# A change to a kernel

A Trainium2 kernel in raw Bass. Each change is traced through the code before it is run; then its result is given, and at the end why.

## The inputs

From the reference program:

~~~python
D_MODEL = 1024
BATCH = 1
SEQ = 256
DEPTH = 1
NORM_EPS = 1e-6
L2_EPS = 1e-6
ROPE_THETA = 500000.0
NEG_INF = -1e30
GDN_HEADS = 8
GDN_DK = 128
GDN_DV = 128
GDN_CONV = 4
GDN_CHUNK = 64
NSA_HEADS = 8
NSA_GROUPS = 2
NSA_REP = NSA_HEADS // NSA_GROUPS
NSA_DK = 128
NSA_DV = 128
ROT_DIM = NSA_DK // 4
CMP_LEN = 32
CMP_STRIDE = 16
SEL_LEN = 64
SEL_TOPK = 16
WINDOW = 512
Q_BLOCK = 128
SEL_FORCE = 1e4
MEM_LEN = 256
XATTN_HEADS = 4
XATTN_DH = 128
N_EXPERTS = 32
TOP_K = 4
D_EXPERT = D_MODEL
SWIGLU_LIMIT = 7.0
SWIGLU_ALPHA = 1.702
MOE_BLOCK = 256
IN_WIDTHS = (
    GDN_HEADS * GDN_DK,
    GDN_HEADS * GDN_DK,
    GDN_HEADS * GDN_DV,
    GDN_HEADS * GDN_DV,
    GDN_HEADS,
    GDN_HEADS,
    NSA_HEADS * NSA_DK,
    NSA_GROUPS * NSA_DK,
    NSA_GROUPS * NSA_DV,
    NSA_GROUPS * NSA_DK,
    NSA_GROUPS * NSA_DV,
    NSA_GROUPS * NSA_DK,
    NSA_GROUPS * NSA_DV,
    NSA_HEADS * 3,
    D_MODEL,
    D_MODEL,
)
D_IN = sum(IN_WIDTHS)
~~~

The reference program's inputs, by name, type and shape:

~~~text
x: float32 [1, 256, 1024]
mem: float32 [1, 256, 1024]
attn_norm_g: float32 [1, 1024]
w_in: float32 [1, 1024, 8744]
gdn_conv_w: float32 [1, 4, 3072]
gdn_a_log: float32 [1, 8]
gdn_dt_bias: float32 [1, 8]
gdn_norm_g: float32 [1, 128]
cmp_pe_k: float32 [1, 32, 128]
cmp_w1_k: float32 [1, 4096, 128]
cmp_w2_k: float32 [1, 128, 128]
cmp_pe_v: float32 [1, 32, 128]
cmp_w1_v: float32 [1, 4096, 128]
cmp_w2_v: float32 [1, 128, 128]
w_branch_a: float32 [1, 1024, 1024]
w_branch_b: float32 [1, 1024, 1024]
w_mix_out: float32 [1, 1024, 1024]
xattn_norm_g: float32 [1, 1024]
mem_norm_g: float32 [1, 1024]
xattn_w_q: float32 [1, 1024, 512]
xattn_w_kv: float32 [1, 1024, 1024]
xattn_w_o: float32 [1, 512, 1024]
ffn_norm_g: float32 [1, 1024]
router_w: float32 [1, 1024, 32]
router_b: float32 [1, 32]
w_gate_up: float32 [1, 32, 1024, 2048]
b_gate_up: float32 [1, 32, 2048]
w_down: float32 [1, 32, 1024, 1024]
b_down: float32 [1, 32, 1024]
final_norm_g: float32 [1024]
~~~

## The kernel

This version passes the check below. Parts that the changes do not touch are left out, as marked.

~~~python
import math
import numpy as np
import concourse.bass as bass
from concourse import mybir
from contextlib import ExitStack
P = 128
D = 1024
KT = D // P
SEQ = 256
TT = SEQ // P
HEADS = 8
GROUPS = 2
REP = HEADS // GROUPS
DH = 128
CONV = 4
ROT = 32
CMP_LEN, CMP_STRIDE = 32, 16
NCMP = (SEQ - CMP_LEN) // CMP_STRIDE + 1
XH = 4
NE = 32
TOPK = 4
CAP = 64
# ... lines 23 to 28 stand in the diff
C_NQ = C_B + 2 * HEADS
C_KC = C_NQ + D
KV = GROUPS * DH
C_VC, C_KS, C_VS, C_KW, C_VW = (C_KC + KV * i for i in range(1, 6))
# ... lines 33 to 40 stand in the diff
K_EPS = K_SEL + NE
NK = K_EPS + 1
R_ROT, R_COS, R_SIN = 0, ROT, ROT + SEQ
NR = ROT + 2 * SEQ
SLOT = 256
RING = 4
def constants():
    c = np.zeros((P, NK), np.float32)
    j, i = np.meshgrid(np.arange(P), np.arange(P), indexing="ij")
    c[:, K_ID:K_ID + P] = j == i
    c[:, K_TRIU:K_TRIU + P] = j <= i
    c[:, K_STRICT:K_STRICT + P] = j < i
# ... lines 53 to 61 stand in the diff
        c[:, K_CMPA + t * NCMP:K_CMPA + (t + 1) * NCMP] = np.where(ok, 0, NEG)
        c[:, K_CMPM + t * NCMP:K_CMPM + (t + 1) * NCMP] = ok
    c[:, K_E:K_E + NE] = np.arange(NE)
    c[:, K_SEL:K_SEL + NE] = np.arange(P)[:, None] % NE == np.arange(NE)
    c[:, K_EPS] = EPS
    r = np.zeros((ROT, NR), np.float32)
    half = ROT // 2
    for m in range(half):
        r[m + half, R_ROT + m] = -1
        r[m, R_ROT + m + half] = 1
    freq = np.exp(np.float32(-math.log(500000.0)) * np.arange(half, dtype=np.float32) * np.float32(2.0 / ROT))
# ... lines 73 to 79 stand in the diff
    def cols(w, c0, k=KT, n=SLOT):
        return w[:, c0:c0 + n].rearrange("(k p) n -> p k n", p=P)
    w_in = a["w_in"]
# ... lines 83 to 86 left out
    N_LOOP = len(chunks)
    N_MB = len(chunks)
    chunks += [cols(w_in, C_MB + c) for c in range(0, D, SLOT)]
    N_VS = len(chunks)
# ... lines 91 to 107 left out
    N_END = len(chunks)
    ctx = ExitStack()
    with ctx:
        def sb(name, shape, dt=f32):
            return ctx.enter_context(nc.sbuf_tensor(name, shape, dt))
        def sem(name):
            return ctx.enter_context(nc.semaphore(name))
        EXPERT = KT * 2 * D + KT * D
        early = sb("early", [P, EXPERT])
        at = {"early": 0, "mid": 0}
        def part(region, name, *dims, rows=P):
# ... lines 119 to 127 left out
        def E(*dims, rows=P):
            return part(early, "early", *dims, rows=rows)
        X = sb("X", [P, TT, D])
        hT = sb("hT", [P, KT, SEQ])
        C = sb("C", [P, NK])
        R = sb("R", [ROT, NR])
        ring = sb("ring", [P, RING, KT * SLOT])
        big = sb("big", [P, 32, SEQ])
        mb = sb("mb", [P, KT, SEQ])
        xkT = sb("xkT", [P, XH, SEQ])
# ... lines 138 to 150 stand in the diff
        OA = EXPERT - HEADS * SEQ
        rowsA, rowsB, memx, Xn = E(P), E(P), E(TT, D), E(TT, D)
        mT = E(KT, SEQ)
        cT = E(3 * HEADS, SEQ)
        assert at["early"] == CT_END
        raw = E(2, 2, SEQ + CONV - 1)
        cy, csg = E(2, 2 * SEQ), E(2, 2 * SEQ)
        GB = E(2, SEQ, rows=HEADS)
# ... lines 159 to 175 stand in the diff
        oaT = E(HEADS, SEQ)
# ... lines 177 to 183 left out
        S = [E(REP, SEQ) for _ in range(2)]
# ... lines 185 to 202 left out
        names = """c_in rope_in rows_in x_in mem_in wba_in ab_in w2_in rt_in gbrow_in bias_in fg_in out_out
# ... lines 204 to 211 stand in the diff
        lg_mm lg_sub lg_exp lg_ok rk_mm pass_ok prep_ok
# ... lines 213 to 215 left out
        ring_in = [sem(f"ring_in{i}") for i in range(RING)]
        gu_in = [sem(f"gu_in{k}") for k in range(KT)]
# ... lines 218 to 223 stand in the diff
        one = C[:, K_ONES:K_ONES + 1]
        def gain(n):
            return colsA[:, CONV * 24 + 8 * n:CONV * 24 + 8 * n + 8]
        def rw(slot):
            return ring[:, slot, :].rearrange("p (k n) -> p k n", k=KT)
# ... lines 229 to 239 left out
        bselb = M(CAP)
# ... lines 241 to 250 stand in the diff
        at["rt"] = 0
# ... lines 252 to 261 left out
        wg = early[:, 0:KT * 2 * D].rearrange("p (k n) -> p k n", k=KT)
        wd = early[:, KT * 2 * D:EXPERT].rearrange("p (k n) -> p k n", k=KT)
# ... lines 264 to 273 left out
        @block.sync
# ... lines 275 to 315 stand in the diff
                    sp.dma_start(wg[:, k, :], a["w_gate_up"][bass.ds(e, 1), k * P:(k + 1) * P, :].rearrange("o p n -> (o p) n")).then_inc(gu_in[k], 16)
                for k in range(KT):
                    sp.wait_ge(s["dn_used"], n * KT + (k + 1 - KT))
                    sp.dma_start(wd[:, k, :], a["w_down"][bass.ds(e, 1), k * P:(k + 1) * P, :].rearrange("o p n -> (o p) n")).then_inc(dn_in[k], 16)
# ... lines 320 to 336 left out
        def _(pe):
            def mm(out, lhsT, rhs, start=True, stop=True):
                return pe.matmul(out, lhsT, rhs, start=start, stop=stop)
            def tr(out, in_):
                n = in_.shape[0]
                return pe.transpose(out, in_, C[0:n, K_ID:K_ID + n])
            def norm_T(n):
                src = x3n if n == 3 else Xn if n < 2 else x2n
# ... lines 345 to 364 left out
            def chunk(slot, nth, turn, src, tok=False, tiles=2, half=None, kt=KT):
                bank = PB[slot % 2]
                if half in (None, 0):
                    pe.wait_ge(ring_in[slot], nth)
                    pe.wait_ge(s["proj_taken"], turn)
                w = rw(slot) if kt == KT else ring[:, slot, 0:kt * SLOT].rearrange("p (k n) -> p k n", k=kt)
                for i in range(2):
                    if half is not None and i != half:
                        continue
                    for k in range(kt):
                        if tok:
                            last = mm(bank[:, i * SLOT:(i + 1) * SLOT], src[:, k, i * P:(i + 1) * P], w[:, k, :], k == 0, k == kt - 1)
                        else:
                            last = mm(bank[:, i * SEQ:(i + 1) * SEQ], w[:, k, i * P:(i + 1) * P], src[:, k, :], k == 0, k == kt - 1)
                if half in (None, 1):
                    last.then_inc(s["proj_done"], 1)
# ... lines 381 to 388 left out
            for q in range(4):
# ... lines 390 to 462 stand in the diff
                chunk_n(n, hT, tok=True)
            for n in range(N_XKV, N_W1):
                chunk_n(n, mT, tok=n >= N_XKV + 2)
            for v in range(2):
                for l in range(CMP_LEN):
                    n = N_W1 + 2 * v + l // 16
                    if l % 16 == 0:
                        pe.wait_ge(ring_in[n % RING], 16 * (n // RING + 1))
                        if l == 0:
                            pe.wait_ge(s["proj_taken"], n + 1)
# ... lines 473 to 484 left out
            for r in range(6):
                if r >= 2:
                    pe.wait_ge(s["rope_ok"], r - 1)
                src = big[0:ROT, 8 + 2 * r:10 + 2 * r, :] if r < 4 else big[0:ROT, 20 + 2 * (r - 4):22 + 2 * (r - 4), :]
# ... lines 489 to 648 left out
        def _(act):
            def fn(out, in_, f=ACT.Copy, **kw):
                return act.activation(out, in_, f, **kw)
            def norm(n, src, junk):
# ... lines 653 to 667 stand in the diff
            act.drain()
            fn(g1[:, 3, :], g1[:, 2, :], ACT.Ln, bias=one[0:HEADS, :]).then_inc(s["sp_exp"], 1)
            act.wait_ge(s["gc_ok"], 1)
            fn(TP[:, 2, :], g1[:, 0, :], ACT.Exp)
# ... lines 672 to 679 stand in the diff
                    act.wait_ge(s["conv_ok"], 4 * it + (j + 1))
# ... lines 681 to 727 stand in the diff
                fn(vtok[:, n - N_VS, :, :].rearrange("p a b -> p (a b)"), PB[n % 2]).then_inc(s["proj_taken"], 1)
            for n in range(N_XKV, N_W1):
                act.wait_ge(s["proj_done"], n + 1)
                i = n - N_XKV
                if i < 2:
                    fn(xkT[:, 2 * i:2 * i + 2, :].rearrange("p a b -> p (a b)"), PB[n % 2]).then_inc(s["proj_taken"], 1)
                else:
                    fn(xv[:, :, (i - 2) * SLOT:(i - 1) * SLOT], PB[n % 2].rearrange("p (a b) -> p a b", b=SLOT)).then_inc(s["proj_taken"], 1)
# ... lines 736 to 741 stand in the diff
            act.wait_ge(s["cs_max"], 1)
            fn(sc, sc, ACT.Exp).then_inc(s["cs_exp"], 1)
# ... lines 744 to 787 left out
            act.wait_ge(s["proj_taken"], N_END + 2)
            norm(3, X, x3n)
            act.wait_ge(s["lg_sub"], 1)
            fn(gate, lw, ACT.Exp).then_inc(s["lg_exp"], 1)
            def experts(t):
                act.wait_ge(s["pgt_mm"], t + 1)
                fn(PGT.rearrange("p a b c -> p (a b c)"), PB[2]).then_inc(s["pgt_ok"], 1)
                for e in range(2):
                    act.wait_ge(s["act_g"], 2 * t + (e + 1))
                    fn(sg, gg, ACT.Sigmoid, scale=ALPHA).then_inc(s["act_s"], 1)
                    act.wait_ge(s["ht_mm"], 2 * t + (e + 1))
# ... lines 799 to 804 stand in the diff
            many = act.value_load(npass[0:1, 0:1], min_val=0, max_val=SEQ)
# ... lines 806 to 811 left out
        def _(dve):
            dr = dve.drain
            def tt(out, a0, a1, op):
                return dve.tensor_tensor(out, a0, a1, op)
            def ts(out, a0, s1, op, s2=None, op2=None):
                return dve.tensor_scalar(out, a0, s1, s2, op) if op2 is None else dve.tensor_scalar(out, a0, s1, s2, op, op2)
            def stt(out, a0, sc_, a1, op, op2):
                return dve.scalar_tensor_tensor(out, a0, sc_, a1, op, op2)
            def bc(v, n):
# ... lines 821 to 828 stand in the diff
                    last = ts(dst[:, t, :], src[:, t, :], stat[:, n, 2, t:t + 1], ALU.mult)
# ... lines 830 to 876 left out
            scale_rows(1, memx, Xn)
# ... lines 878 to 926 stand in the diff
                    win = big[:, 16 + 2 * v + g, :].rearrange("p (m b) -> p b m", b=CMP_STRIDE)
# ... lines 928 to 935 left out
            stt(flat2(oaT), flat2(oaT), colsB[:, 2 * CMP_LEN:2 * CMP_LEN + 1], flat2(zs), ALU.mult, ALU.mult).then_inc(s["z_ok"], 1)
# ... lines 937 to 942 left out
            for r in range(6):
                i = 8 + 2 * r if r < 4 else 20 + 2 * (r - 4)
                src = big[0:ROT, i:i + 2, :]
# ... lines 946 to 958 left out
            r1, r2 = small[:, 32:48], small[:, 48:64]
# ... lines 960 to 976 left out
            def maxima(i):
# ... lines 978 to 983 left out
                src = psum[:, o:o + REP * w].rearrange("p (a b) -> p a b", b=w)
# ... lines 985 to 1135 left out
            last.then_inc(s["fin_ok"], 1)
        @block.gpsimd
# ... lines 1138 to 1143 stand in the diff
                for j in range(RING):
# ... lines 1145 to 1163 stand in the diff
            pool.tensor_copy(bspl, btmp)
            pool.drain()
            tt(btmp, btmp, bspl, ALU.subtract)
            pool.drain()
            pool.tensor_copy(bmid, btmp)
            pool.drain()
            tt(btmp, btmp, bmid, ALU.subtract)
            pool.drain()
            pool.tensor_copy(bspl[NE:2 * NE, :], bmid[NE:2 * NE, :])
            pool.drain()
            pool.tensor_copy(bspl[2 * NE:3 * NE, :], btmp[2 * NE:3 * NE, :]).then_inc(s["prep_ok"], 1)
# ... lines 1175 to 1179 left out
def kernel(**inputs):
# ... lines 1181 to 1183 left out
    arrays = {}
# ... lines 1185 to 1191 stand in the diff
    r = run_bass_kernel_spmd(nc, [{"in_" + n: v for n, v in arrays.items()}], core_ids=[0])
    return r.results[0]["out"]
~~~

## The check

Each version is built for the chip and then run in the instruction-level simulator with its race detector on. The run must end, and the outputs must be finite and agree with the reference within bounds. A version can fail by a data race, a semaphore race, a deadlock, NaN or inf, wrong values, a read of memory that it has not written, or a refusal by the build. The simulator fills memory that was never written with NaN and refuses most reads of bytes that still belong to an earlier tile. The race detector takes semaphore waits and drains, with what follows from them, as order. Queue order serves between TensorE's matmuls and transposes, except in the row-tile case below; on another engine it does not order a compute instruction's write after an earlier compute instruction's read, whatever the distance. It also counts as data races, when nothing orders them, two engines on one PSUM bank and 32-partition quadrant, reads included; two matmuls from different row tiles of one tiling mode into one bank and quadrant; and two Pool instructions in which different Q7 cores both read or both write the same 16 partitions, the cores being counted from each operand's start partition. A wait on an engine's compute instruction covers its earlier compute instructions. Most reads of SBUF or PSUM bytes last written under another tensor's name are refused, padding included.

## Change 1, to the kernel above

~~~diff
--- before.py
+++ after.py
@@ -23,6 +23,7 @@
 EPS = 1e-6
 NEG = -1e30
 LIMIT, ALPHA = 7.0, 1.702
+FILL = (3, 5)
 LEVELS = 7
 SCALE = DH ** -0.5
 C_B = 4 * D
@@ -33,8 +34,7 @@
 C_NG = C_KC + 6 * KV
 C_MA = C_NG + 3 * HEADS
 C_MB = C_MA + D
-K_ID, K_TRIU, K_STRICT, K_ONES, K_ZERO, K_CAUSAL, K_IOTA, K_LEVEL = (P * i for i in range(8))
-K_CMPA = K_LEVEL + LEVELS * P
+K_ID, K_TRIU, K_STRICT, K_ONES, K_ZERO, K_CAUSAL, K_IOTA, K_CMPA = (P * i for i in range(8))
 K_CMPM = K_CMPA + TT * NCMP
 K_E = K_CMPM + TT * NCMP
 K_SEL = K_E + NE
@@ -53,9 +53,10 @@
     c[:, K_ONES:K_ONES + P] = 1
     c[:, K_CAUSAL:K_CAUSAL + P] = np.where(i <= j, 0, NEG)
     c[:, K_IOTA:K_IOTA + P] = i % CAP
+    lv = np.zeros((P, LEVELS * P), np.float32)
     for n in range(LEVELS):
         s = 1 << n
-        c[:, K_LEVEL + n * P:K_LEVEL + (n + 1) * P] = (j // (2 * s) == i // (2 * s)) & (j // s % 2 == 0) & (i // s % 2 == 1)
+        lv[:, n * P:(n + 1) * P] = (j // (2 * s) == i // (2 * s)) & (j // s % 2 == 0) & (i // s % 2 == 1)
     for t in range(TT):
         q = t * P + np.arange(P)[:, None]
         ok = np.arange(NCMP)[None] * CMP_STRIDE + CMP_LEN - 1 <= q
@@ -73,7 +74,7 @@
     ang = np.arange(SEQ, dtype=np.float32)[None] * freq[:, None].astype(np.float32)
     r[:, R_COS:R_COS + SEQ] = np.tile(np.cos(ang), (2, 1))
     r[:, R_SIN:R_SIN + SEQ] = np.tile(np.sin(ang), (2, 1))
-    return c, r
+    return c, lv, r
 def build(nc, a, dbg=None):
     f32, bf16, i32 = mybir.dt.float32, mybir.dt.bfloat16, mybir.dt.int32
     ALU, ACT, AX = mybir.AluOpType, mybir.ActivationFunctionType, mybir.AxisListType
@@ -138,13 +139,17 @@
         xv = sb("xv", [P, TT, XH * DH])
         colsA = sb("colsA", [P, P])
         colsB = sb("colsB", [P, 2 * CMP_LEN + 1])
-        w_ba = sb("w_ba", [P, KT, 2 * HEADS])
-        w_ng = sb("w_ng", [P, KT, 3 * HEADS])
+        bspl = sb("bspl", [3 * NE, 3 * D], bf16)[:, :]
         w_rt = sb("w_rt", [P, KT, NE])
         TK = sb("TK", [P, 4, TT, HEADS])
         gates = sb("gates", [P, TT, 3 * HEADS])
         stat = sb("stat", [P, 5, 3, TT])
         small = sb("small", [P, 96])
+        levels = mb[:, :, :].rearrange("p a b -> p (a b)")[:, 0:LEVELS * P]
+        eG = xkT[:, :, :].rearrange("p a b -> p (a b)").rearrange("p (h n) -> p h n", n=P)
+        xvf = xv[:, :, :].rearrange("p a b -> p (a b)")
+        w_ba = xvf[:, 0:KT * 2 * HEADS].rearrange("p (k n) -> p k n", k=KT)
+        w_ng = xvf[:, KT * 2 * HEADS:KT * 5 * HEADS].rearrange("p (k n) -> p k n", k=KT)
         STAGE = 2 * P + 2 * TT * D
         MT_END = STAGE + KT * SEQ
         CT_END = MT_END + 3 * HEADS * SEQ
@@ -159,17 +164,17 @@
         TP = E(4, SEQ, rows=HEADS)
         g1 = E(4, SEQ, rows=HEADS)
         abias = E(4, rows=HEADS)
-        gates_end = at["early"]
         at["early"] = 0
-        sqq, sqk, vst, lnq, lnk = (E(2 * SEQ) for _ in range(5))
-        qn, kn = E(2, TT, P), E(2, TT, P)
-        vb, qd = E(4, P), E(2, P)
+        EDm, EDB = E(HEADS, TT, P), E(HEADS, TT, P)
         assert at["early"] <= STAGE
         at["early"] = CT_END
-        dd, EDm, QKm, AT, LT, M1s, Tm, Um = (E(4, P) for _ in range(8))
-        kd, eG, S1, vn = E(4, P), E(2, P), E(2, P), E(2, P)
-        u, wT, sqo, lno = LT, M1s, dd, Tm
-        at["early"] = max(at["early"], gates_end)
+        QKm, AT, kd, vb, Um = ([E(4, P) for _ in range(2)] for _ in range(5))
+        qd = [E(2, P) for _ in range(2)]
+        LT, M1s, Tm, dd, u, sqo, lno = (E(4, P) for _ in range(7))
+        wT, S1, vn = E(2, P), E(2, P), E(2, P)
+        assert at["early"] <= OA
+        sq, lnr, ddh = QKm, AT, [kd[0][:, 2 * i:2 * i + 2, :] for i in range(2)]
+        at["early"] = OA - HEADS * 2 * SEQ - 16
         GBrow = E(HEADS, 2 * SEQ, rows=1)
         assert at["early"] <= OA
         at["early"] = OA
@@ -204,8 +209,8 @@
         cols_tr cols_ok sq_n rinv_n xn_n tr_n hT_n
         ba_mm ba_sig sp_lin sp_exp gc_ok gc_exp tp_ok tp_tr tk_ok pads
         proj_done proj_taken conv_ok sig_ok mul_ok
-        body_free sq_ok ss_mm rinv_g qk_ok pre_mm dd_ok ed_ok u0_ok t0_mm t0_ok lt_ok m1_mm m1_ok c_mm tu_ok
-        u_mm u_ok w_ok s_mm s_ok ws_mm vn_ok o_mm sqo_ok so_mm lno_ok
+        lv_in sq_ok ss_mm rinv_g qk_ok bc_mm dd_ok ed_ok tab_ok pre_mm qkm_ok kd_ok vt_mm vb_ok u0_ok qd_ok t0_mm t0_ok lt_ok m1_mm m1_ok c_mm tu_ok
+        u_mm u_ok w_ok s_mm s_ok ws_mm vn_ok o_mm sqo_ok so_mm lno_ok oa_ok
         blk_ok w1_act w2_mm w2_ok qcopy rope_mm rope_ok
         sc_mm sc_read mx_ok ex_ok pn_ok tp_mm tp_taken cs_mm cs_max cs_exp cs_ok ct_mm ct_ok pv_mm pv_ok
         zsig z_ok mixed
@@ -218,6 +223,8 @@
         dn_in = [sem(f"dn_in{k}") for k in range(KT)]
         psum = ctx.enter_context(nc.psum_tensor("psum", [P, 8 * 512], f32))
         PB = [psum[:, 512 * i:512 * (i + 1)] for i in range(8)]
+        def flat2(v):
+            return v.rearrange("p a b -> p (a b)")
         ident = C[:, K_ID:K_ID + P]
         ones = C[:, K_ONES:K_ONES + P]
         eps = C[:, K_EPS:K_EPS + 1]
@@ -241,10 +248,10 @@
         assert at["mid"] <= 32 * SEQ
         rflat = ring[:, :, :].rearrange("p a b -> p (a b)")
         B3 = 3 * NE
-        btmp = rflat[0:B3, 0:3 * D]
-        bmid = rflat[0:B3, 3 * D:3 * D + 3 * D // 2].bitcast(bf16)
-        bspl = rflat[0:B3, 3 * D + 3 * D // 2:6 * D].bitcast(bf16)
-        fgb = rflat[:, 6 * D:7 * D]
+        DN0 = KT * 2 * D
+        btmp = early[0:B3, DN0:DN0 + 3 * D]
+        bmid = early[0:B3, DN0 + 3 * D:DN0 + 3 * D + 3 * D // 2].bitcast(bf16)
+        fgb = rflat[:, 0:D]
         bselv = bselb.bitcast(bf16)
         rb = small[0:1, 0:NE]
         mbf = mb[:, :, :].rearrange("p a b -> p (a b)")
@@ -275,41 +282,34 @@
         def _(sp):
             sp.dma_start(X[:, :, :], a["x"].rearrange("o (t p) d -> p (o t) d", p=P)).then_inc(s["x_in"], 16)
             sp.dma_start(C[:, :], a["tab"]).then_inc(s["c_in"], 16)
-            sp.dma_start(rowsA[0:CONV * 24, :], a["gdn_conv_w"].rearrange("t (c d) -> (t c) d", d=P)).then_inc(s["rows_in"], 16)
-            for n, g in enumerate(("attn_norm_g", "xattn_norm_g", "mem_norm_g", "ffn_norm_g")):
-                sp.dma_start(rowsA[CONV * 24 + 8 * n:CONV * 24 + 8 * n + 8, :], a[g].rearrange("o (c d) -> (o c) d", d=P)).then_inc(s["rows_in"], 16)
-            sp.dma_start(rowsB[0:32, :], a["cmp_pe_k"]).then_inc(s["rows_in"], 16)
-            sp.dma_start(rowsB[32:64, :], a["cmp_pe_v"]).then_inc(s["rows_in"], 16)
-            sp.dma_start(rowsB[64:65, :], a["gdn_norm_g"]).then_inc(s["rows_in"], 16)
-            sp.dma_start(w_ba[:, :, :], cols(w_in, C_B, n=2 * HEADS)).then_inc(s["wba_in"], 16)
-            sp.dma_start(w_ng[:, :, :], cols(w_in, C_NG, n=3 * HEADS)).then_inc(s["wba_in"], 16)
-            sp.dma_start(abias[:, 0:1], a["gdn_a_log"].rearrange("o h -> h o")).then_inc(s["ab_in"], 16)
-            sp.dma_start(abias[:, 1:2], a["gdn_dt_bias"].rearrange("o h -> h o")).then_inc(s["ab_in"], 16)
             sp.dma_start(memx, a["mem"].rearrange("o (t p) d -> p (o t) d", p=P)).then_inc(s["mem_in"], 16)
-            sp.dma_start(R[:, :], a["rope"]).then_inc(s["rope_in"], 16)
             for n, src in enumerate(chunks):
                 if n >= RING:
                     sp.wait_ge(s["proj_done"], n - RING + 1)
                 k = src.shape[1]
                 dst = ring[:, n % RING, 0:k * src.shape[2]].rearrange("p (k n) -> p k n", k=k)
                 sp.dma_start(dst, src).then_inc(ring_in[n % RING], 16)
-                if n == N_LOOP:
-                    sp.wait_ge(s["body_free"], 5)
+                if n == RING:
+                    sp.dma_start(levels, a["levels"]).then_inc(s["lv_in"], 16)
+                    sp.dma_start(R[:, :], a["rope"]).then_inc(s["rope_in"], 16)
+                if n == N_VS:
+                    sp.wait_ge(s["oa_ok"], 4)
                     sp.dma_start(w2[:, 0, :], a["cmp_w2_k"]).then_inc(s["w2_in"], 16)
                     sp.dma_start(w2[:, 1, :], a["cmp_w2_v"]).then_inc(s["w2_in"], 16)
                     sp.dma_start(w_rt[:, :, :], a["router_w"].rearrange("(k p) n -> p k n", p=P)).then_inc(s["rt_in"], 16)
                     sp.dma_start(rb, a["router_b"]).then_inc(s["rt_in"], 16)
             sp.wait_ge(s["pv_ok"], 4)
             sp.wait_ge(s["mixed"], 1)
-            for k in range(KT):
-                sp.dma_start(wg[:, k, :], a["w_gate_up"][0, k * P:(k + 1) * P, :]).then_inc(gu_in[k], 16)
-            for k in range(KT):
-                sp.dma_start(wd[:, k, :], a["w_down"][0, k * P:(k + 1) * P, :]).then_inc(dn_in[k], 16)
-            sp.wait_ge(s["proj_done"], N_END)
             for i in range(3):
                 sp.dma_start(btmp[i * NE:(i + 1) * NE, 0:2 * D], a["b_gate_up"]).then_inc(s["bias_in"], 16)
                 sp.dma_start(btmp[i * NE:(i + 1) * NE, 2 * D:3 * D], a["b_down"]).then_inc(s["bias_in"], 16)
+            for k in range(KT):
+                sp.dma_start(wg[:, k, :], a["w_gate_up"][0, k * P:(k + 1) * P, :]).then_inc(gu_in[k], 16)
+            sp.wait_ge(s["proj_done"], N_END)
             sp.dma_start(fgb, a["final_norm_g"].rearrange("(o d) -> o d", o=1).to_broadcast([P, D])).then_inc(s["fg_in"], 16)
+            sp.wait_ge(s["prep_ok"], 1)
+            for k in range(KT):
+                sp.dma_start(wd[:, k, :], a["w_down"][0, k * P:(k + 1) * P, :]).then_inc(dn_in[k], 16)
             def expert(n, e):
                 for k in range(KT):
                     sp.wait_ge(s["gu_used"], n * KT + (k + 1 - KT))
@@ -390,73 +390,122 @@
                 for t in range(TT):
                     last = tr(PB[6][:, (q * TT + t) * HEADS:(q * TT + t + 1) * HEADS], TP[:, q, t * P:(t + 1) * P])
             last.then_inc(s["tp_tr"], 1)
+            filled = [0]
+            def fill(count):
+                for j in range(filled[0], min(filled[0] + count, 2 * KT * (N_LOOP - 12))):
+                    n, i, k = 12 + j // (2 * KT), j // KT % 2, j % KT
+                    if (i, k) == (0, 0):
+                        pe.wait_ge(ring_in[n % RING], 16 * (n // RING + 1))
+                        pe.wait_ge(s["proj_taken"], n + 1)
+                    last = mm(PB[n % 2][:, i * SEQ:(i + 1) * SEQ], rw(n % RING)[:, k, i * P:(i + 1) * P], hT[:, k, :], k == 0, k == KT - 1)
+                    if (i, k) == (1, KT - 1):
+                        last.then_inc(s["proj_done"], 1)
+                filled[0] += count
             pe.wait_ge(s["gbrow_in"], 16 * HEADS)
-            pe.wait_ge(s["tk_ok"], 1)
-            with pe.Fori(0, HEADS // 2) as b:
-                def fill(i):
-                    j, half = divmod(i, 2)
-                    chunk(j, 16 * b + 16 * 4, 4 * b + (13 + j), hT, half=half)
-                pe.wait_ge(s["sq_ok"], b + 1)
-                mm(PB[2][:, :], ones, sqq)
-                mm(PB[3][:, :], ones, sqk).then_inc(s["ss_mm"], 1)
-                fill(0)
-                pe.wait_ge(s["qk_ok"], b + 1)
-                for h in range(2):
-                    mm(PB[4 + h][:, :], C[0:1, K_ONES:K_ONES + P], GBrow[0:1, bass.ds(2 * b + h, 1), :].rearrange("p a b -> p (a b)"))
-                for h in range(2):
-                    for t in range(TT):
-                        m = slice((2 * h + t) * P, (2 * h + t + 1) * P)
-                        mm(PB[6][:, m], kn[:, h, t, :], kn[:, h, t, :])
-                        mm(PB[7][:, m], kn[:, h, t, :], qn[:, h, t, :])
-                        tr(PB[2][:, m], kn[:, h, t, :])
-                        last = tr(PB[3][:, m], vst[:, (2 * h + t) * P:(2 * h + t + 1) * P])
-                last.then_inc(s["pre_mm"], 1)
-                fill(1)
+            for i in range(HEADS):
+                pe.wait_ge(s["sq_ok"], i + 1)
+                if i >= 2:
+                    pe.wait_ge(s["rinv_g"], i - 1)
+                mm(PB[4 + i % 2], ones, flat2(sq[i % 2])).then_inc(s["ss_mm"], 1)
+                if i >= 2:
+                    pe.wait_ge(s["tab_ok"], i - 1)
+                mm(PB[2 + i % 2], C[0:1, K_ONES:K_ONES + P], GBrow[0:1, i, :]).then_inc(s["bc_mm"], 1)
+                fill(8)
+            def before(b, part):
+                if part == 0:
+                    if b == 0:
+                        pe.wait_ge(s["qk_ok"], HEADS)
+                        pe.wait_ge(s["rinv_g"], HEADS)
+                    elif b >= 2:
+                        pe.wait_ge(s["oa_ok"], b - 1)
+                    for h in range(2):
+                        for t in range(TT):
+                            m, k, q = slice((2 * h + t) * P, (2 * h + t + 1) * P), HEADS + 2 * b + h, 2 * b + h
+                            f = slice(t * P, (t + 1) * P)
+                            mm(PB[5][:, m], cT[:, k, f], cT[:, k, f])
+                            mm(PB[6][:, m], cT[:, k, f], cT[:, q, f])
+                            last = tr(PB[7][:, m], cT[:, k, f])
+                    last.then_inc(s["pre_mm"], 1)
+                else:
+                    pe.wait_ge(s["kd_ok"], b + 1)
+                    for h in range(2):
+                        for t in range(TT):
+                            last = tr(PB[7][:, (2 * h + t) * P:(2 * h + t + 1) * P], cT[:, 2 * HEADS + 2 * b + h, t * P:(t + 1) * P])
+                    last.then_inc(s["vt_mm"], 1)
+            def after(b, part):
+                B = b % 2
+                if part == 0:
+                    pe.wait_ge(s["tu_ok"], 6 * b + 6)
+                    if b < 3:
+                        pe.wait_ge(s["qkm_ok"], b + 2)
+                    for m in range(4):
+                        mm(PB[5][:, m * P:(m + 1) * P], Um[B][:, m, :], vb[B][:, m, :])
+                    for h in range(2):
+                        last = mm(PB[6][:, h * P:(h + 1) * P], kd[B][:, 2 * h + 1, :], Um[B][:, 2 * h + 1, :])
+                    last.then_inc(s["u_mm"], 1)
+                elif part == 1:
+                    pe.wait_ge(s["u_ok"], b + 1)
+                    if b < 3:
+                        pe.wait_ge(s["vb_ok"], b + 2)
+                    for h in range(2):
+                        last = mm(PB[7][:, h * P:(h + 1) * P], kd[B][:, 2 * h, :], u[:, 2 * h, :])
+                    last.then_inc(s["s_mm"], 1)
+                elif part == 2:
+                    pe.wait_ge(s["w_ok"], b + 1)
+                    pe.wait_ge(s["s_ok"], b + 1)
+                    for h in range(2):
+                        last = mm(PB[6][:, h * P:(h + 1) * P], wT[:, h, :], S1[:, h, :])
+                    last.then_inc(s["ws_mm"], 1)
+                elif part == 3:
+                    pe.wait_ge(s["vn_ok"], b + 1)
+                    for h in range(2):
+                        o = PB[5][:, h * SEQ:(h + 1) * SEQ]
+                        mm(o[:, 0:P], u[:, 2 * h, :], QKm[B][:, 2 * h, :])
+                        mm(o[:, P:SEQ], S1[:, h, :], qd[B][:, h, :], True, False)
+                        last = mm(o[:, P:SEQ], vn[:, h, :], QKm[B][:, 2 * h + 1, :], False, True)
+                    last.then_inc(s["o_mm"], 1)
+                else:
+                    pe.wait_ge(s["sqo_ok"], b + 1)
+                    mm(PB[7], ones, flat2(sqo)).then_inc(s["so_mm"], 1)
+            def side(b, gap):
+                if b and gap < 5:
+                    after(b - 1, gap)
+                if b < 3 and gap in (6, 8):
+                    before(b + 1, (gap - 6) // 2)
+            before(0, 0)
+            fill(6)
+            before(0, 1)
+            fill(6)
+            for b in range(HEADS // 2):
+                B = b % 2
                 pe.wait_ge(s["u0_ok"], b + 1)
                 for m in range(4):
-                    last = tr(PB[2][:, m * P:(m + 1) * P], Um[:, m, :])
+                    last = tr(PB[2][:, m * P:(m + 1) * P], Um[B][:, m, :])
                 last.then_inc(s["t0_mm"], 1)
+                fill(2)
                 pe.wait_ge(s["t0_ok"], b + 1)
                 for lv in range(1, LEVELS):
                     pe.wait_ge(s["lt_ok"], 6 * b + lv)
                     if lv > 1:
-                        pe.wait_ge(s["tu_ok"], 6 * b + (lv - 1))
+                        pe.wait_ge(s["tu_ok"], 6 * b + lv - 1)
                     for m in range(4):
                         last = mm(PB[2][:, m * P:(m + 1) * P], LT[:, m, :], Tm[:, m, :])
                     last.then_inc(s["m1_mm"], 1)
-                    if 2 <= 1 + lv <= 7:
-                        fill(1 + lv)
+                    side(b, 2 * lv - 2)
+                    fill(FILL[0])
                     pe.wait_ge(s["m1_ok"], 6 * b + lv)
                     if lv < LEVELS - 1:
                         for m in range(4):
-                            mm(PB[3][:, m * P:(m + 1) * P], Um[:, m, :], M1s[:, m, :])
+                            mm(PB[3][:, m * P:(m + 1) * P], Um[B][:, m, :], M1s[:, m, :])
                     for m in range(4):
-                        last = mm(PB[4][:, m * P:(m + 1) * P], M1s[:, m, :], Um[:, m, :])
+                        last = mm(PB[4][:, m * P:(m + 1) * P], M1s[:, m, :], Um[B][:, m, :])
                     last.then_inc(s["c_mm"], 1)
-                pe.wait_ge(s["tu_ok"], 6 * b + 6)
-                for m in range(4):
-                    mm(PB[2][:, m * P:(m + 1) * P], Um[:, m, :], vb[:, m, :])
-                for h in range(2):
-                    last = mm(PB[3][:, h * P:(h + 1) * P], kd[:, 2 * h + 1, :], Um[:, 2 * h + 1, :])
-                last.then_inc(s["u_mm"], 1)
-                pe.wait_ge(s["u_ok"], b + 1)
-                for h in range(2):
-                    last = mm(PB[4][:, h * P:(h + 1) * P], kd[:, 2 * h, :], u[:, 2 * h, :])
-                last.then_inc(s["s_mm"], 1)
-                pe.wait_ge(s["w_ok"], b + 1)
-                pe.wait_ge(s["s_ok"], b + 1)
-                for h in range(2):
-                    last = mm(PB[5][:, h * P:(h + 1) * P], wT[:, h, :], S1[:, h, :])
-                last.then_inc(s["ws_mm"], 1)
-                pe.wait_ge(s["vn_ok"], b + 1)
-                for h in range(2):
-                    o = PB[6][:, h * SEQ:(h + 1) * SEQ]
-                    mm(o[:, 0:P], u[:, 2 * h, :], QKm[:, 2 * h, :])
-                    mm(o[:, P:SEQ], S1[:, h, :], qd[:, h, :], True, False)
-                    last = mm(o[:, P:SEQ], vn[:, h, :], QKm[:, 2 * h + 1, :], False, True)
-                last.then_inc(s["o_mm"], 1)
-                pe.wait_ge(s["sqo_ok"], b + 1)
-                mm(PB[7][:, :], ones, sqo.rearrange("p a b -> p (a b)")).then_inc(s["so_mm"], 1)
+                    side(b, 2 * lv - 1)
+                    fill(FILL[1])
+            for part in range(5):
+                after(3, part)
+                fill(3)
+            fill(16 * N_LOOP)
             for n in range(N_MB, N_VS):
                 chunk_n(n, hT)
             for n in range(N_VS, N_XKV):
@@ -653,15 +702,19 @@
                 for t in range(TT):
                     fn(junk[:, t, :], src[:, t, :], ACT.Square, accum_out=stat[:, n, 0, t:t + 1])
                 act.drain()
+                if n == 0:
+                    act.wait_ge(s["c_in"], 16)
                 fn(stat[:, n, 1, :], stat[:, n, 0, :], ACT.Ln, scale=1.0 / D, bias=eps)
                 act.drain()
                 fn(stat[:, n, 2, :], stat[:, n, 1, :], ACT.Exp, scale=-0.5).then_inc(s["rinv_n"], 1)
+            act.sem_inc(s["proj_taken"], 2)
             act.wait_ge(s["x_in"], 16)
-            act.wait_ge(s["c_in"], 16)
+            act.preload_act_table_set("natural_log_exp_and_others")
             norm(0, X, Xn)
             act.wait_ge(s["ba_mm"], 1)
             fn(GB[:, 1, :], PB[6][0:HEADS, 0:SEQ], ACT.Sigmoid)
             fn(gates[:, :, :], PB[7][:, 0:TT * 3 * HEADS].rearrange("p (t n) -> p t n", t=TT), ACT.Sigmoid).then_inc(s["ba_sig"], 1)
+            act.preload_act_table_set("natural_log_exp_and_others")
             act.wait_ge(s["sp_lin"], 1)
             fn(g1[:, 2, :], g1[:, 1, :], ACT.Exp, scale=-1.0)
             fn(abias[:, 2:3], abias[:, 0:1], ACT.Exp)
@@ -672,8 +725,8 @@
             fn(g1[:, 2, :], GB[:, 0, :], ACT.Exp).then_inc(s["gc_exp"], 1)
             for h in range(HEADS):
                 act.dma_start(GBrow[:, h, :], GB[h:h + 1, :, :].rearrange("p a b -> p (a b)")).then_inc(s["gbrow_in"], 16)
-            act.sem_inc(s["proj_taken"], 2)
             act.wait_ge(s["pads"], 1)
+            act.preload_act_table(ACT.Sigmoid)
             with act.Fori(0, 3) as it:
                 for j in range(RING):
                     act.wait_ge(s["proj_done"], 4 * it + (j + 1))
@@ -681,47 +734,66 @@
                     fn(raw[:, j % 2, :, CONV - 1:], PB[j % 2].rearrange("p (a b) -> p a b", b=SEQ)).then_inc(s["proj_taken"], 1)
                     act.wait_ge(s["conv_ok"], 4 * it + (j + 3))
                     fn(csg[:, j % 2, :], cy[:, j % 2, :], ACT.Sigmoid).then_inc(s["sig_ok"], 1)
+            act.preload_act_table_set("natural_log_exp_and_others")
             act.wait_ge(s["mem_in"], 16)
             act.wait_ge(s["tr_n"], 4)
             norm(1, memx, Xn)
-            with act.Fori(0, HEADS // 2) as b:
-                def out(j):
-                    act.wait_ge(s["proj_done"], 4 * b + (13 + j))
-                    fn(big[:, bass.ds(8 * b + 2 * j, 2), :].rearrange("p a b -> p (a b)"), PB[j % 2]).then_inc(s["proj_taken"], 1)
-                act.wait_ge(s["ss_mm"], b + 1)
-                fn(lnq, PB[2], ACT.Ln, bias=eps)
-                fn(lnk, PB[3], ACT.Ln, bias=eps)
+            taken = iter(range(12, N_LOOP))
+            def out(count=1):
+                for _ in range(count):
+                    n = next(taken, None)
+                    if n is not None:
+                        act.wait_ge(s["proj_done"], n + 1)
+                        fn(flat2(big[:, 2 * (n - 12):2 * (n - 12) + 2, :]), PB[n % 2]).then_inc(s["proj_taken"], 1)
+            for i in range(HEADS):
+                act.wait_ge(s["ss_mm"], i + 1)
+                if i >= 2:
+                    act.wait_ge(s["qk_ok"], i - 1)
+                fn(flat2(lnr[i % 2]), PB[4 + i % 2], ACT.Ln, bias=eps)
                 act.drain()
-                fn(lnq, lnq, ACT.Exp, scale=-0.5)
-                fn(lnk, lnk, ACT.Exp, scale=-0.5).then_inc(s["rinv_g"], 1)
-                act.wait_ge(s["dd_ok"], b + 1)
-                fn(EDm.rearrange("p a b -> p (a b)"), dd.rearrange("p a b -> p (a b)"), ACT.Exp)
-                for h in range(2):
-                    last = fn(eG[:, h, :], PB[4 + h][:, P:SEQ], ACT.Exp)
-                last.then_inc(s["ed_ok"], 1)
-                out(0)
+                fn(lnr[i % 2], lnr[i % 2], ACT.Exp, scale=-0.5).then_inc(s["rinv_g"], 1)
+                act.wait_ge(s["dd_ok"], i + 1)
+                fn(EDm[:, i, :, :], ddh[i % 2], ACT.Exp)
+                fn(eG[:, i, :], PB[2 + i % 2][:, P:SEQ], ACT.Exp).then_inc(s["ed_ok"], 1)
+                if i % 2:
+                    out()
+            def after(b, part):
+                if part == 0:
+                    act.wait_ge(s["u_mm"], b + 1)
+                    fn(flat2(u), PB[5]).then_inc(s["u_ok"], 1)
+                elif part == 1:
+                    act.wait_ge(s["s_mm"], b + 1)
+                    fn(flat2(S1), PB[7][:, 0:SEQ]).then_inc(s["s_ok"], 1)
+                elif part == 3:
+                    act.wait_ge(s["o_mm"], b + 1)
+                    fn(flat2(sqo), PB[5], ACT.Square).then_inc(s["sqo_ok"], 1)
+                elif part == 4:
+                    act.wait_ge(s["so_mm"], b + 1)
+                    fn(flat2(lno), PB[7], ACT.Ln, scale=1.0 / DH, bias=eps)
+                    act.drain()
+                    fn(lno, lno, ACT.Exp, scale=-0.5).then_inc(s["lno_ok"], 1)
+            for b in range(HEADS // 2):
                 act.wait_ge(s["t0_mm"], b + 1)
-                fn(Tm.rearrange("p a b -> p (a b)"), PB[2]).then_inc(s["t0_ok"], 1)
+                fn(flat2(Tm), PB[2]).then_inc(s["t0_ok"], 1)
                 for lv in range(1, LEVELS):
                     act.wait_ge(s["m1_mm"], 6 * b + lv)
-                    fn(M1s.rearrange("p a b -> p (a b)"), PB[2]).then_inc(s["m1_ok"], 1)
+                    fn(flat2(M1s), PB[2]).then_inc(s["m1_ok"], 1)
+                    if b and 2 * lv - 2 < 5:
+                        after(b - 1, 2 * lv - 2)
                     if lv % 2 == 0:
-                        out(lv // 2)
-                act.wait_ge(s["u_mm"], b + 1)
-                fn(u.rearrange("p a b -> p (a b)"), PB[2]).then_inc(s["u_ok"], 1)
-                act.wait_ge(s["s_mm"], b + 1)
-                fn(S1.rearrange("p a b -> p (a b)"), PB[4][:, 0:SEQ]).then_inc(s["s_ok"], 1)
-                act.wait_ge(s["o_mm"], b + 1)
-                fn(sqo.rearrange("p a b -> p (a b)"), PB[6], ACT.Square).then_inc(s["sqo_ok"], 1)
-                act.wait_ge(s["so_mm"], b + 1)
-                fn(lno.rearrange("p a b -> p (a b)"), PB[7], ACT.Ln, scale=1.0 / DH, bias=eps)
-                act.drain()
-                fn(lno, lno, ACT.Exp, scale=-0.5).then_inc(s["lno_ok"], 1)
+                        out()
+                    if b and 2 * lv - 1 < 5:
+                        after(b - 1, 2 * lv - 1)
+            for part in range(5):
+                after(3, part)
+            out(N_LOOP)
+            act.preload_act_table(ACT.Sigmoid)
             for n in range(N_MB, N_VS):
                 act.wait_ge(s["proj_done"], n + 1)
                 i = 2 * (n - N_MB)
                 fn(mb[:, i:i + 2, :].rearrange("p a b -> p (a b)"), PB[n % 2], ACT.Sigmoid).then_inc(s["proj_taken"], 1)
             fn(big[:, 24:32, :], big[:, 24:32, :], ACT.Sigmoid)
+            act.wait_ge(s["oa_ok"], 4)
             fn(zs, big[:, 0:8, :], ACT.Sigmoid).then_inc(s["zsig"], 1)
             for n in range(N_VS, N_XKV):
                 act.wait_ge(s["proj_done"], n + 1)
@@ -736,6 +808,7 @@
             for v in range(2):
                 act.wait_ge(s["proj_done"], N_W1 + 2 * v + 2)
                 fn(s1g[:, v, :], PB[v][:, 0:GROUPS * NCMP], ACT.Sigmoid).then_inc(s["proj_taken"], 2)
+            act.preload_act_table_set("natural_log_exp_and_others")
             act.wait_ge(s["w2_mm"], 1)
             fn(ccT, PB[0][:, 0:GROUPS * NCMP])
             fn(vc, PB[0][0:NCMP, 64:64 + KV].rearrange("p (a b) -> p a b", b=DH)).then_inc(s["w2_ok"], 1)
@@ -799,6 +872,7 @@
                     fn(hTt.rearrange("p a b -> p (a b)"), PB[2]).then_inc(s["ht_ok"], 1)
                     act.wait_ge(s["dn_used"], 16 * t + 8 * (e + 1))
                     fn(ys, PB[3]).then_inc(s["y_ok"], 1)
+            act.preload_act_table(ACT.Sigmoid)
             with act.Fori(0, NE // 2) as t:
                 experts(t)
             act.wait_ge(s["pass_ok"], 1)
@@ -821,8 +895,6 @@
                 return v.unsqueeze(len(v.shape)).to_broadcast([*v.shape, n])
             def mid(v, n):
                 return v.unsqueeze(1).to_broadcast([v.shape[0], n, *v.shape[1:]])
-            def flat2(v):
-                return v.rearrange("p a b -> p (a b)")
             def scale_rows(n, src, dst):
                 dve.wait_ge(s["rinv_n"], n + 1)
                 for t in range(TT):
@@ -878,49 +950,79 @@
             norm_out(1, mT)
             dve.wait_ge(s["tp_tr"], 1)
             dve.tensor_copy(TK[:, :, :, :].rearrange("p a b c -> p (a b c)"), PB[6][:, 0:4 * TT * HEADS]).then_inc(s["tk_ok"], 1)
-            dr().then_inc(s["body_free"], 1)
-            with dve.Fori(0, HEADS // 2) as b:
-                dve.wait_ge(s["rinv_g"], b + 1)
-                stt(qn.rearrange("p a b c -> p (a b c)"), flat2(cT[:, bass.ds(2 * b, 2), :]), SCALE, lnq, ALU.mult, ALU.mult)
-                tt(kn.rearrange("p a b c -> p (a b c)"), flat2(cT[:, bass.ds(2 * b + HEADS, 2), :]), lnk, ALU.mult).then_inc(s["qk_ok"], 1)
-                dve.wait_ge(s["pre_mm"], b + 1)
-                def tk(q, t, h):
-                    return TK[:, q, t, bass.ds(2 * b + h, 1)]
-                for h in range(2):
-                    for t in range(TT):
-                        last = ts(dd[:, 2 * h + t, :], PB[4 + h][:, t * P:(t + 1) * P], tk(1, t, h), ALU.subtract, 0.0, ALU.min)
+            dr()
+            for i in range(HEADS):
+                dve.wait_ge(s["bc_mm"], i + 1)
+                if i >= 2:
+                    dve.wait_ge(s["ed_ok"], i - 1)
+                for t in range(TT):
+                    last = ts(ddh[i % 2][:, t, :], PB[2 + i % 2][:, t * P:(t + 1) * P], TK[:, 1, t, i:i + 1], ALU.subtract, 0.0, ALU.min)
                 last.then_inc(s["dd_ok"], 1)
-                for h in range(2):
-                    for t in range(TT):
-                        m = 2 * h + t
-                        ts(kd[:, m, :], PB[2][:, m * P:(m + 1) * P], tk(2 + t, t, h), ALU.mult)
-                        ts(vb[:, m, :], PB[3][:, m * P:(m + 1) * P], tk(0, t, h), ALU.mult)
-                dve.wait_ge(s["ed_ok"], b + 1)
-                tt(EDm, EDm, mid(C[:, K_TRIU:K_TRIU + P], 4), ALU.mult)
-                tt(qd, qn[:, :, 1, :], eG, ALU.mult)
+                dve.wait_ge(s["rinv_g"], i + 1)
+                f = flat2(cT[:, 2 * i:2 * i + 2, :])
+                if i < 4:
+                    stt(f, f, SCALE, flat2(lnr[i % 2]), ALU.mult, ALU.mult).then_inc(s["qk_ok"], 1)
+                else:
+                    tt(f, f, flat2(lnr[i % 2]), ALU.mult).then_inc(s["qk_ok"], 1)
+                dve.wait_ge(s["ed_ok"], i + 1)
+                tt(EDm[:, i, :, :], EDm[:, i, :, :], mid(C[:, K_TRIU:K_TRIU + P], TT), ALU.mult)
                 dr()
-                tt(flat2(QKm), flat2(EDm), PB[7], ALU.mult)
-                tt(flat2(AT), flat2(EDm), PB[6], ALU.mult)
-                dr()
-                for h in range(2):
-                    v = AT[:, 2 * h:2 * h + 2, :]
-                    tt(flat2(v), flat2(v), PB[4 + h][:, SEQ:2 * SEQ], ALU.mult)
-                dr()
-                tt(dd, AT, mid(C[:, K_LEVEL:K_LEVEL + P], 4), ALU.mult)
-                dr()
-                tt(Um, mid(ident, 4), dd, ALU.subtract).then_inc(s["u0_ok"], 1)
+                tt(flat2(EDB[:, i, :, :]), flat2(EDm[:, i, :, :]), PB[2 + i % 2][:, SEQ:2 * SEQ], ALU.mult).then_inc(s["tab_ok"], 1)
+            def before(b, part):
+                B = b % 2
+                e = slice(2 * b, 2 * b + 2)
+                if part == 0:
+                    dve.wait_ge(s["pre_mm"], b + 1)
+                    tt(flat2(AT[B]), EDB[:, e, :, :].rearrange("p a b c -> p (a b c)"), PB[5], ALU.mult)
+                    tt(flat2(QKm[B]), EDm[:, e, :, :].rearrange("p a b c -> p (a b c)"), PB[6], ALU.mult).then_inc(s["qkm_ok"], 1)
+                elif part == 1:
+                    for h in range(2):
+                        for t in range(TT):
+                            m = 2 * h + t
+                            last = ts(kd[B][:, m, :], PB[7][:, m * P:(m + 1) * P], TK[:, 2 + t, t, 2 * b + h:2 * b + h + 1], ALU.mult)
+                    last.then_inc(s["kd_ok"], 1)
+                elif part == 2:
+                    dve.wait_ge(s["vt_mm"], b + 1)
+                    for h in range(2):
+                        for t in range(TT):
+                            m = 2 * h + t
+                            last = ts(vb[B][:, m, :], PB[7][:, m * P:(m + 1) * P], TK[:, 0, t, 2 * b + h:2 * b + h + 1], ALU.mult)
+                    last.then_inc(s["vb_ok"], 1)
+                    tt(dd, AT[B], mid(levels[:, 0:P], 4), ALU.mult)
+                elif part == 3:
+                    dr()
+                    tt(Um[B], mid(ident, 4), dd, ALU.subtract).then_inc(s["u0_ok"], 1)
+                elif part == 4:
+                    tt(qd[B], cT[:, e, P:SEQ], eG[:, e, :], ALU.mult).then_inc(s["qd_ok"], 1)
+            def after(b, part):
+                if part == 0:
+                    dve.wait_ge(s["u_mm"], b + 1)
+                    dve.tensor_copy(flat2(wT), PB[6][:, 0:SEQ]).then_inc(s["w_ok"], 1)
+                elif part == 2:
+                    dve.wait_ge(s["ws_mm"], b + 1)
+                    tt(vn, u[:, 1:4:2, :], PB[6][:, 0:SEQ].rearrange("p (a b) -> p a b", b=P), ALU.subtract).then_inc(s["vn_ok"], 1)
+                elif part == 4:
+                    dve.wait_ge(s["lno_ok"], b + 1)
+                    tt(flat2(oaT[:, 2 * b:2 * b + 2, :]), flat2(lno), PB[5], ALU.mult).then_inc(s["oa_ok"], 1)
+            dve.wait_ge(s["lv_in"], 16)
+            for part in range(5):
+                before(0, part)
+            for b in range(HEADS // 2):
+                B = b % 2
                 for lv in range(1, LEVELS):
-                    dve.wait_ge(s["c_mm"], 6 * b + lv)
-                    if lv < LEVELS - 1:
-                        tt(flat2(Tm), flat2(Tm), PB[3], ALU.subtract)
-                    tt(flat2(Um), flat2(Um), PB[4], ALU.subtract).then_inc(s["tu_ok"], 1)
-                dve.wait_ge(s["u_mm"], b + 1)
-                dve.tensor_copy(flat2(wT)[:, 0:SEQ], PB[3][:, 0:SEQ]).then_inc(s["w_ok"], 1)
-                dve.wait_ge(s["ws_mm"], b + 1)
-                tt(vn, u[:, 1:4:2, :], PB[5][:, 0:SEQ].rearrange("p (a b) -> p a b", b=P), ALU.subtract).then_inc(s["vn_ok"], 1)
-                dve.wait_ge(s["lno_ok"], b + 1)
-                tt(flat2(oaT[:, bass.ds(2 * b, 2), :]), flat2(lno), PB[6], ALU.mult)
-                dr().then_inc(s["body_free"], 1)
+                    for half in range(2):
+                        gap = 2 * lv - 2 + half
+                        if half:
+                            dve.wait_ge(s["c_mm"], 6 * b + lv)
+                            if lv < LEVELS - 1:
+                                tt(flat2(Tm), flat2(Tm), PB[3], ALU.subtract)
+                            tt(flat2(Um[B]), flat2(Um[B]), PB[4], ALU.subtract).then_inc(s["tu_ok"], 1)
+                        if b and gap < 5:
+                            after(b - 1, gap)
+                        if b < 3 and gap >= 7:
+                            before(b + 1, gap - 7)
+            for part in range(5):
+                after(3, part)
             dve.wait_ge(s["proj_taken"], N_LOOP + 2)
             for v in range(2):
                 for g in range(GROUPS):
@@ -1138,6 +1240,17 @@
         def _(pool):
             def tt(out, a0, a1, op=ALU.mult):
                 return pool.tensor_tensor(out, a0, a1, op)
+            for n, src in ((0, "gdn_conv_w"), *enumerate(("attn_norm_g", "xattn_norm_g", "mem_norm_g", "ffn_norm_g"), 1)):
+                r0, r1 = (0, CONV * 24) if n == 0 else (CONV * 24 + 8 * n - 8, CONV * 24 + 8 * n)
+                v = a[src].rearrange("t (c d) -> (t c) d", d=P)
+                pool.dma_start(rowsA[r0:r1, :], v).then_inc(s["rows_in"], 16)
+            pool.dma_start(rowsB[0:32, :], a["cmp_pe_k"]).then_inc(s["rows_in"], 16)
+            pool.dma_start(rowsB[32:64, :], a["cmp_pe_v"]).then_inc(s["rows_in"], 16)
+            pool.dma_start(rowsB[64:65, :], a["gdn_norm_g"]).then_inc(s["rows_in"], 16)
+            pool.dma_start(w_ba, cols(w_in, C_B, n=2 * HEADS)).then_inc(s["wba_in"], 16)
+            pool.dma_start(w_ng, cols(w_in, C_NG, n=3 * HEADS)).then_inc(s["wba_in"], 16)
+            pool.dma_start(abias[:, 0:1], a["gdn_a_log"].rearrange("o h -> h o")).then_inc(s["ab_in"], 16)
+            pool.dma_start(abias[:, 1:2], a["gdn_dt_bias"].rearrange("o h -> h o")).then_inc(s["ab_in"], 16)
             pool.sem_inc(s["mul_ok"], 2)
             pool.memset(raw, 0.0).then_inc(s["pads"], 1)
             with pool.Fori(0, 3) as it:
@@ -1145,19 +1258,20 @@
                     pool.wait_ge(s["sig_ok"], 4 * it + (j + 1))
                     tt(cT[:, bass.ds(8 * it + 2 * j, 2), :].rearrange("p a b -> p (a b)"), cy[:, j % 2, :], csg[:, j % 2, :]).then_inc(s["mul_ok"], 1)
             pool.drain()
-            with pool.Fori(0, HEADS // 2) as b:
-                pool.wait_ge(s["body_free"], b + 1)
-                q, k, v = (cT[:, bass.ds(2 * b + i * HEADS, 2), :].rearrange("p a b -> p (a b)") for i in range(3))
-                tt(sqq, q, q)
-                tt(sqk, k, k)
-                pool.tensor_copy(vst, v).then_inc(s["sq_ok"], 1)
+            for i in range(HEADS):
+                if i >= 2:
+                    pool.wait_ge(s["ss_mm"], i - 1)
+                f = flat2(cT[:, 2 * i:2 * i + 2, :])
+                tt(flat2(sq[i % 2]), f, f).then_inc(s["sq_ok"], 1)
+            pool.wait_ge(s["lv_in"], 16)
+            for b in range(HEADS // 2):
                 pool.wait_ge(s["u0_ok"], b + 1)
                 for lv in range(1, LEVELS):
-                    if lv > 1:
-                        pool.wait_ge(s["m1_mm"], 6 * b + (lv - 1))
-                    m = C[:, K_LEVEL + lv * P:K_LEVEL + (lv + 1) * P]
-                    tt(LT, AT, m.unsqueeze(1).to_broadcast([P, 4, P])).then_inc(s["lt_ok"], 1)
-            pool.wait_ge(s["body_free"], 5)
+                    if lv > 1 or b:
+                        pool.wait_ge(s["m1_mm"], 6 * b + lv - 1)
+                    m = levels[:, lv * P:(lv + 1) * P]
+                    tt(LT, AT[b % 2], m.unsqueeze(1).to_broadcast([P, 4, P])).then_inc(s["lt_ok"], 1)
+            pool.wait_ge(s["oa_ok"], 4)
             pool.wait_ge(s["proj_taken"], N_LOOP + 2)
             pool.tensor_copy(qr, big[:, 8:16, :]).then_inc(s["qcopy"], 1)
             pool.wait_ge(s["bias_in"], 16 * 6)
@@ -1185,7 +1299,7 @@
     for name in ["x", "mem", "final_norm_g"] + _DEPTH:
         v = np.ascontiguousarray(inputs[name])
         arrays[name] = v[0] if name in _DEPTH and name not in _ROWS else v
-    arrays["tab"], arrays["rope"] = constants()
+    arrays["tab"], arrays["levels"], arrays["rope"] = constants()
     aps = {n: nc.dram_tensor("in_" + n, v.shape, mybir.dt.from_np(v.dtype), kind="ExternalInput").ap() for n, v in arrays.items()}
     aps["out"] = nc.dram_tensor("out", (1, SEQ, D), mybir.dt.float32, kind="ExternalOutput").ap()
     build(nc, aps)
~~~

### Trace

1. Hunks in order.
- Tables: `K_LEVEL` leaves `C` and becomes the input `levels`, a view of `mb`.
- Allocation: `bspl` becomes its own tensor. `w_ba` and `w_ng` are views of `xv`, and `eG` is a view of `xkT`. The `early` region is laid out anew, and `btmp`, `bmid` move into it.
- Semaphores: `body_free` goes; `lv_in`, `bc_mm`, `tab_ok`, `qkm_ok`, `kd_ok`, `vt_mm`, `vb_ok`, `qd_ok`, `oa_ok` arrive.
- SP: small loads go to Pool, and the bias loads precede `wg` and `wd`.
- PE, ACT, DVE, Pool: the `Fori` body is unrolled into a table phase (`i` = 0..7) and a pipeline (`before`, `after`, `fill`). The PE wait on `tk_ok` goes.
- ACT: `sem_inc(proj_taken, 2)` moves first, and table preloads are added.

2. SBUF space in bytes per partition. early 98304, X 8192, hT 8192, C 1021*4=4084, R 2176, ring 32768, big 32768, mb 8192, xkT 4096, xv 4096, colsA 512, colsB 260, bspl 6144, w_rt 1024, TK 256, gates 192, stat 120, small 384, npass 4. The sum is 211764. The Trainium skill's SBUF page gives about 208 KiB usable, so about 1,100 bytes remain, and rounding to 32 adds under 100.

3. `early`, in floats: STAGE 4352, CT_END 12544, OA 22528. EDm and EDB end at 4096, under STAGE. From 12544, five double arrays take 5120 (17664), qd 512 (18176), seven singles 3584 (21760), and wT, S1, vn 768, ending at 22528. The assert `<= OA` holds with equality. GBrow runs from 18416 to 22512, and abias ended at 18192, so the row DMAs do not hit their source.

4. Can the table phase overwrite live bytes? EDm lies over memx, but ACT writes it after `dd_ok`, which DVE gives after `norm_out(1)`. sq[0] lies over raw. Pool has waited for the twelfth `sig_ok`, and ACT waited `conv_ok` before that. lnr lies over cy and ddh over csg; `pool.drain()` precedes `sq_ok`, which precedes `ss_mm` and `bc_mm`. GBrow overlaps dd and LT, which are first written after `vt_mm` and `u0_ok`, both behind the last `bc_mm`.

5. Table phase reuse, i=2: PE waits `rinv_g` 1 before PB[4] and `tab_ok` 1 before PB[2]. ACT waits `qk_ok` 1 before lnr[0], and DVE waits `ed_ok` 1 before ddh[0]. On one bank, DVE reads dd's source, ACT reads eG's after `dd_ok`, and DVE reads beta after `ed_ok`. The bank never has two engines at once. At i=7 the same pairs hold with counts 6.

6. Is PB[2..5] free at i=0? Formerly `tk_ok` stood here, and `sq_ok` also followed DVE's `body_free`, behind `norm_out(1)`. Both are gone. The remaining waits printed here, `gbrow_in` and `sq_ok`, reach back to the conv work only. The banks and waits of `norm_T` are left out, so whether DVE could still be reading one of these banks stays undecided.

7. Fill counts. N_LOOP-12 = 16 chunks (big has 32 rows), so 256 matmuls. After the table phase 64 are issued, then 76; each b adds 50: 126, 176, 226, 256. Chunk c starts at 16c and needs c-1 evacuations. ACT does 4 in the table phase and 3 per b. Chunk 6 starts at b=0 lv=3 and needs 5, the fifth being at lv=2. Chunk 12 starts at b=2 lv=2 second half and needs 11, done at lv=2 before ACT's `after(1,3)`. Chunk 15 starts at b=3 lv=2 second half and needs 14, done at lv=2. In reverse, out 10 (b=1 lv=6) needs 160 issued and 168 are; out 16 needs 256, reached at b=3 lv=4. No cycle forms.

8. Pipeline, b=0. PE `before(0,0)` fills PB[5..7]; DVE makes AT, QKm, kd; PE waits `kd_ok` before the v transposes into PB[7]. DVE reads AT for dd after `vt_mm`, which follows `kd_ok` and so AT's write. `dr()` stands between dd and Um. qd has no direct waiter, but `vn_ok` is later on DVE and covers it.

9. Pipeline, b=1. PE gap 0 waits `tu_ok` 6 and `qkm_ok` 2 before rewriting PB[5], PB[6]; gap 1 waits `vb_ok` 2 before PB[7]. `u0_ok` for b=1 is raised before DVE's last PB[4] read, yet `c_mm` lv=1 comes behind gap 0's `tu_ok` 6. DVE gap 2 waits `ws_mm`, PE gap 3 waits `vn_ok`, ACT waits `o_mm`, PE gap 4 waits `sqo_ok`, and DVE gap 4 waits `lno_ok`. Each producer precedes its consumer. Gap 6 waits `oa_ok` b-1 in terms of the next b, so PB[5] is released.

10. Double buffers: at gaps 7 to 11 DVE rewrites index (b+1)%2, last read by `after(b-1, ...)` at gaps 0 to 3; `pre_mm` is later in PE's order. AT's Pool readers passed through `lt_ok` to PE. Tail, b=3: PB[5] rewritten after `tu_ok` 24, which DVE issues after its `oa_ok` 3.

11. Accumulation in PB[5]: head 0's group closes before head 1's `start=True`, which clears bits, not data. The sums survive.

12. Borrowed views. `levels` is loaded at n=4 and awaited by DVE and Pool; ACT overwrites mb after `m1_mm` 24, behind Pool's last read. eG is dead before `oa_ok` 4, which ACT awaits before the xkT chunks. w_ba is read before `ba_mm`, long before xv is written. All are same-tensor views, so names match.

13. Moved loads: rows_in remains 8 DMAs, 1+4+3. Row ranges for n=1..4 are 96..128. btmp ends at 19456 and bmid at 20992; `wd` waits `prep_ok`, after Pool's last read. `fgb` waits `proj_done` N_END.

14. After the last `oa_ok`, DVE has no drain before the block work at the `win` line. The `proj_taken` wait does not cover the read of lno. The destination is left out. oaT itself is safe through `oa_ok` 4 to `zsig`, provided DVE awaits `zsig` in lines left out.

15. Weighing: no printed line shows a failure. The riskiest new access is PE's first write of PB[2] and PB[4] without `tk_ok`, followed by the undrained block writes; both hang on unseen lines, and would be data races. Among visible accesses the riskiest is PB[4] at lv=1, closed by `pe.wait_ge(s["tu_ok"], 6 * b + 6)`. A pass is the forecast, with a data race as the main alternative.

Verdict before the run: it passes the check (chance of passing: 62 in 100).

### Result

The version passed the check.

## Why change 1 passed

A near version failed with a data race:

~~~text
RaceCondition: Single-core race (core 0)
READ(TK) without proper synchronization with prior op WRITE(TK) which is DVE instruction #122, but this READ is only synchronized with DVE instructions through #121.
Prior Instruction I-3667 : DVE TensorCopy wait:S[tp_tr]>=1 out=[dt.float32@TK_set:[[64, 128], [1, 64]]] in=[dt.float32@psum_set+3072:[[4096, 128], [1, 64]]]  update:S[tk_ok]++1
[cut]
~~~

From that version to this one:

~~~diff
--- before.py
+++ after.py
@@ -794,4 +794,5 @@
                 fn(mb[:, i:i + 2, :].rearrange("p a b -> p (a b)"), PB[n % 2], ACT.Sigmoid).then_inc(s["proj_taken"], 1)
             fn(big[:, 24:32, :], big[:, 24:32, :], ACT.Sigmoid)
+            act.wait_ge(s["oa_ok"], 4)
             fn(zs, big[:, 0:8, :], ACT.Sigmoid).then_inc(s["zsig"], 1)
             for n in range(N_VS, N_XKV):
@@ -950,4 +951,5 @@
             dve.wait_ge(s["tp_tr"], 1)
             dve.tensor_copy(TK[:, :, :, :].rearrange("p a b c -> p (a b c)"), PB[6][:, 0:4 * TT * HEADS]).then_inc(s["tk_ok"], 1)
+            dr()
             for i in range(HEADS):
                 dve.wait_ge(s["bc_mm"], i + 1)
~~~

The easiest place to break is the per-partition scalar `TK`. DVE writes it with the `tensor_copy` from `PB[6]` that waits on `tp_tr`. The same engine then reads `TK[:, 1, t, i:i + 1]` as scalar operand of the first `ts(ddh[i % 2]...` at `i` = 0.

Before the change, PE waited on `tk_ok` ahead of the matmuls behind `pre_mm`, and DVE waited on `pre_mm` before its first scalar read. DVE also ran `dr().then_inc(s["body_free"], 1)` after the copy. The change removes PE's wait, and the new `bc_mm`, on which DVE now waits before that read, does not imply that the copy has finished. The bare `dr()` after the copy now gives the order.

The near version differs here by exactly that `dr()`. It also lacks ACT's `act.wait_ge(s["oa_ok"], 4)` before the write of `zs`, which stands far behind this pair and cannot order it. Its message names the pair's write as the `TensorCopy` waiting on `tp_tr` and raising `tk_ok`, DVE #122, while the read of `TK` is synchronized only through #121. The reader's id is cut; it is likely the first `ts`.

The deciding rule is the check's: semaphore waits and drains count as order, and the message fits it, since DVE's queue order alone did not put the read after the write. The Trainium skill's VectorE page agrees, reporting stale `[P,1]` scalar operands on trn2 without a semaphore or an intervening op. This pair was not run on a chip.

The trace in hindsight. The recounts hold: 211764 bytes, `early` ending at 22528, 64, 76 and then 50 fill matmuls per `b` capped at 256, and 8 `rows_in` loads.

Steps 7 to 10 carried the forecast. The gap lies in step 6: it noted that `tk_ok` is gone but asked only about PSUM banks, not about DVE's own read of `TK`. The `dr()` that closes this is never named, and step 15 ranked other accesses as riskiest.

Steps 6 and 14 rested on left-out lines. The pass shows no race there in the simulator: PE's first writes to the table banks, and the block writes after the last `oa_ok`. It settles neither for the chip.

To carry over. When a change removes another engine's wait on a DVE result, check whether that wait also ordered DVE's own later read of it, above all a `[P,1]` scalar operand, and find the drain or semaphore that does so now.
